# A change to a kernel

A Trainium2 kernel in raw Bass. Each change is traced through the code before it is run; then its result is given, and at the end why.

## The inputs

From the reference program:

~~~python
D_MODEL = 1024
BATCH = 1
SEQ = 128
DEPTH = 1
DEC_BATCH = 1
DEC_SEQ = 2048
PAST_LEN = 128
GRID_W = 64
D_MIX = D_MODEL
D_ATT = D_MIX // 2
D_CONV = D_MIX - D_ATT
HEAD_DIM = 64
V_DIM = 2 * HEAD_DIM
N_ATT_HEADS = D_ATT // V_DIM
CONV_W = 3
ROPE_FREQS = HEAD_DIM // 4
ROPE_BASE = 10000.0
Q_BLOCK = 128
EPS = 1e-6
SPLITS = (D_ATT, D_ATT, D_ATT, D_ATT, D_CONV, D_CONV, D_CONV, D_CONV)
D_IN = sum(SPLITS)
kernel_name = "hymba_diffattn_shortconv_dit_step"
_drawn_inputs = setup_inputs
def setup_inputs(seed: int = 0) -> dict:
    key = jax.random.key(seed)
    ks = jax.random.split(key, 20)
    f = jnp.float32
    nrm = lambda k, s, sc: jax.random.normal(k, s, f) * sc
    return {
        "x_prompt": nrm(ks[0], (BATCH, SEQ, D_MODEL), 1.0),
        "x_sample": nrm(ks[1], (DEC_BATCH, DEC_SEQ, D_MODEL), 1.0),
        "cache_k": nrm(ks[2], (DEC_BATCH, DEPTH, PAST_LEN, N_ATT_HEADS, 2, HEAD_DIM), 1.0),
        "cache_v": nrm(ks[3], (DEC_BATCH, DEPTH, PAST_LEN, N_ATT_HEADS, V_DIM), 1.0),
        "c": nrm(ks[4], (DEC_BATCH, D_MODEL), 1.0),
        "c_ctx": nrm(ks[5], (D_MODEL,), 1.0),
        "norm_w": 1.0 + nrm(ks[6], (DEPTH, D_MODEL), 0.02),
        "w_ada": nrm(ks[7], (DEPTH, D_MODEL, 3 * D_MODEL), 0.5 * D_MODEL ** -0.5),
        "b_ada": nrm(ks[8], (DEPTH, 3 * D_MODEL), 0.02),
        "w_in": nrm(ks[9], (DEPTH, D_MODEL, D_IN), D_MODEL ** -0.5),
        "q_norm_w": 1.0 + nrm(ks[10], (DEPTH, HEAD_DIM), 0.02),
        "k_norm_w": 1.0 + nrm(ks[11], (DEPTH, HEAD_DIM), 0.02),
        "lambda_q1": nrm(ks[12], (DEPTH, HEAD_DIM), 0.1),
        "lambda_k1": nrm(ks[13], (DEPTH, HEAD_DIM), 0.1),
        "lambda_q2": nrm(ks[14], (DEPTH, HEAD_DIM), 0.1),
        "lambda_k2": nrm(ks[15], (DEPTH, HEAD_DIM), 0.1),
        "subln_w": 1.0 + nrm(ks[16], (DEPTH, V_DIM), 0.02),
        "conv_w": nrm(ks[17], (DEPTH, CONV_W, D_CONV), CONV_W ** -0.5),
        "conv_b": nrm(ks[18], (DEPTH, D_CONV), 0.02),
        "w_out": nrm(ks[19], (DEPTH, D_MIX, D_MODEL), D_MIX ** -0.5),
    }
def setup_inputs(seed=0):
    import zlib
    import numpy as np
    out = dict(_drawn_inputs(seed))
    spreads = {}
    factors = {'cache_k': 8.0,
     'cache_v': 8.0,
     'norm_w': 2.843,
     'q_norm_w': 8.0,
     'k_norm_w': 2.739,
     'lambda_q1': 8.0,
     'lambda_k1': 4.597,
     'lambda_q2': 64.0,
     'lambda_k2': 8.0,
     'subln_w': 64.0,
     'conv_b': 26.682}
    for name, (base, spread) in spreads.items():
        noise = np.random.default_rng([zlib.crc32(name.encode()), seed]).standard_normal(out[name].shape)
        drawn = base * np.exp(spread * noise) if base else spread * noise
        out[name] = __import__('jax').numpy.asarray(drawn.astype(out[name].dtype))
    for name, factor in factors.items():
        out[name] = (out[name] * factor).astype(out[name].dtype)
    return out
~~~

## The kernel

This version passes the check below. Parts that the changes do not touch are left out, as marked.

~~~python
import math
from contextlib import ExitStack
import numpy as np
import concourse.bass as bass
from concourse import mybir
F32 = mybir.dt.float32
F32R = mybir.dt.float32r
ALU = mybir.AluOpType
ACT = mybir.ActivationFunctionType
AX = mybir.AxisListType
P = 128
D = 1024
DJ = D // P
SAMPLE, PROMPT, CACHE = 2048, 128, 128
T = SAMPLE + PROMPT
KEYS = SAMPLE + CACHE
KCOLS = KEYS + PROMPT
H = 4
HD = 64
N = 512
NG = -(-T // N)
GW = -(-T // (NG * 64)) * 64
GROUPS = [(g * GW, min(GW, T - g * GW)) for g in range(NG)]
TG = NG - 1
SPLIT = SAMPLE - GROUPS[TG][0]
XG = 256
XGROUPS = [(g * XG, XG) for g in range(SAMPLE // XG)] + [(SAMPLE, PROMPT)]
XN = len(XGROUPS)
KT = KEYS // P
TILES = T // P
EPS = 1e-6
LAM_INIT = 0.8 - 0.6 * math.exp(-0.3 * 0)
BANKS = 5
QK_UNITS = 2 * NG
# ... lines 35 to 44 left out
G0 = T - 3 * P
NT = H * QT
WO0 = 5
def wait(eng, sem, value):
    if isinstance(value, int) and value <= 0:
        return
    eng.wait_ge(sem, value)
def hymba_layer(nc, a):
    spill = {}
    for name, shape in (("k", [H, 2, P, KCOLS]), ("q", [H, 2, P, T]), ("v", [H, P, TILES, P]),
                        ("ga", [H, P, T]), ("cv", [H, 2, P, T]), ("att", [H, P, T])):
        spill[name] = nc.dram_tensor(f"spill_{name}", shape, F32, kind="Internal").ap()
    ctx = ExitStack()
    with ctx:
        def sb(name, shape, dt=F32, c=ctx):
            return c.enter_context(nc.sbuf_tensor(name, shape, dt))
        def sem(name):
            return ctx.enter_context(nc.semaphore(name))
        ps = ctx.enter_context(nc.psum_tensor("ps", [P, 8, N], F32))
        cst = sb("cst", [P, 3, P])
        ident, ones, blk = cst[:, 0], cst[:, 1], cst[:, 2]
        small = sb("small", [P, 67])
        norm_w, qk_w, subln = small[:, 0:8], small[:, 8:10], small[:, 10:11]
# ... lines 68 to 88 stand in the diff
                wad = sb("wad", [P, 4, 4, DJ, P], F32, mctx)
                raw2 = sb("raw2", [P, 2, DJ, P], F32, mctx)
                modr = sb("modr", [P, 16 * P], F32, mctx)
                craw = sb("craw", [P, H * P], F32, mctx)
            with ExitStack() as gctx:
                wga = sb("wga", [P, 2, DJ, T], F32, gctx)
# ... lines 95 to 104 stand in the diff
            e1 = sb("e1", [P, 2, KEYS], F32, bctx)
            e0 = sb("e0", [P, 4, KEYS], F32, bctx)
            with ExitStack() as kctx:
                sb("kpad", [P, P], F32, kctx)
                kp = sb("kp", [P, H, T], F32R, kctx)
            at = sb("at", [P, 2, KT, 2 * P], F32, bctx)
            vb = sb("vb", [P, KT, P], F32, bctx)
            atto = sb("atto", [P, 2, 2 * P], F32, bctx)
# ... lines 113 to 115 left out
            with ExitStack() as pctx:
# ... lines 117 to 124 left out
        with ExitStack() as cctx:
            atr = sb("atr", [P, H, N], F32, cctx)
            csr = sb("csr", [P, 4, N], F32, cctx)
            sb("pad0", [P, 2 * KEYS - 8 * N], F32, cctx)
            mixc0 = sb("mixc0", [P, 2, H, N], F32R, cctx)
            gar = sb("gar", [P, H, N], F32, cctx)
            sb("pad1", [P, 2 * KEYS + 16 * P - 12 * N], F32, cctx)
            cy = sb("cy", [P, 2, N], F32, cctx)
            sb("pad2a", [P, KEYS - 2 * N], F32, cctx)
            yo = sb("yo", [P, 4, N], F32, cctx)
            sb("pad3", [P, KEYS - 4 * N], F32, cctx)
            mixa0 = sb("mixa0", [P, 2, H, N], F32R, cctx)
            sb("pad4", [P, 2 * KEYS - 8 * N], F32, cctx)
            xr0 = sb("xr0", [P, DJ, N], F32, cctx)
            sb("pad5", [P, 2 * KEYS - 8 * N], F32, cctx)
            mixc1 = sb("mixc1", [P, 2, H, N], F32R, cctx)
            mixa1 = sb("mixa1", [P, 2, H, N], F32R, cctx)
            xr1 = sb("xr1", [P, DJ, N], F32, cctx)
        mixc, mixa, xr = (mixc0, mixc1), (mixa0, mixa1), (xr0, xr1)
        xs = scr[:, 0:4096].rearrange("p (b j t) -> p b j t", b=2, j=DJ)
        xt = scr[:, 4096:6144].rearrange("p (i d) -> p i d", i=2)
        dg = scr[:, 6144:6656].rearrange("p (b i t) -> p b i t", b=2, i=2)
        def xbuf(g):
            return xs[:, g % 2, :, 0:XGROUPS[g][1]]
# ... lines 149 to 155 stand in the diff
        ub = scr[:, 7 * N:7 * N + SAMPLE + 2]
        up = scr[:, 7 * N + SAMPLE + 2:7 * N + SAMPLE + 2 + PROMPT + 2]
        g0 = 7 * N + SAMPLE + PROMPT + 4
        gcb = scr[:, g0:g0 + T]
        def useq(tg):
            c0, n = GROUPS[tg]
            return [(ub, c0, slice(0, n))] if tg < TG else [(ub, c0, slice(0, SPLIT)), (up, 0, slice(SPLIT, n))]
        def behind(tg):
            return (GROUPS[tg][0] - 1 if tg else 0), (T if tg == TG else GROUPS[tg][0] + GROUPS[tg][1] - 1)
# ... lines 165 to 176 left out
        gate_tr = sem("gate_tr")
# ... lines 178 to 185 left out
        stored = sem("stored")
        v_stored = [sem(f"v_stored{i}") for i in range(2)]
        q_stored = [sem(f"q_stored{i}") for i in range(2)]
        aux_stored = sem("aux_stored")
        lam_ch = sem("lam_ch")
        lam_e = sem("lam_e")
        sc_ready = sem("sc_ready")
# ... lines 193 to 198 stand in the diff
        xn_ready = sem("xn_ready")
        h32_ready = sem("h32_ready")
        hhi_ready = sem("hhi_ready")
        hlo_ready = sem("hlo_ready")
        w_hi = sem("w_hi")
        w_lo = sem("w_lo")
        z_mm = sem("z_mm")
# ... lines 206 to 209 left out
        q_lo = sem("q_lo")
# ... lines 211 to 269 left out
        V_UNITS = TILES
        QK0 = V_UNITS
        CV0 = V_UNITS + H * QK_UNITS
# ... lines 273 to 277 left out
        def f32(ap):
            return ap.bitcast(F32)
        def r32(ap):
            return ap.bitcast(F32R)
        def v_tiles(g):
            return range(max(0, 2 * g - 3), 2 * g - 1) if g < XN else range(2 * g - 3, TILES)
# ... lines 284 to 287 left out
        def _(sp):
# ... lines 289 to 292 left out
            sp.dma_start(lamv[:], a["lam"]).then_inc(s_const, 16)
# ... lines 294 to 318 left out
            sp.wait_ge(sq_ready, 1)
# ... lines 320 to 323 left out
            for hl, src in ((0, vhi), (1, vlo)):
                sp.dma_start(spill["k"][:, hl, :, T:KCOLS].rearrange("h p t -> p h t"),
# ... lines 326 to 331 left out
            sp.wait_ge(sq_ready, 2)
# ... lines 333 to 336 left out
            for g in range(1, XN + 1):
                if g + 1 < XN:
                    sp.wait_ge(hlo_ready, g)
                    load_xs(g + 1)
                if g + 2 < XN:
                    sp.wait_ge(sq_ready, g + 2)
# ... lines 343 to 349 left out
                if g == XN:
                    sp.wait_ge(hlo_ready, XN)
                    sp.dma_start(scr[:, 0:2 * T], a["rope"]).then_inc(s_rope, 16)
# ... lines 353 to 357 left out
            for h in range(H):
                for u in range(QK_UNITS):
                    c0, n = GROUPS[u % NG]
# ... lines 361 to 372 left out
                    sp.wait_ge(q_hi, QK_UNITS * h + u + 1)
                    if u == NG - 1:
                        sp.dma_start(a["new_k"][h], qt1[u % 2][:, SPLIT:n]).then_inc(aux_stored, 16)
                    sp.wait_ge(q_lo, QK_UNITS * h + u + 1)
                    dst = spill["k"] if u < NG else spill["q"]
                    for hl, src in ((0, qhi), (1, qlo)):
                        sp.dma_start(dst[h, hl, :, c0:c0 + n], src[u % 2][:, 0:n]).then_inc(q_stored[u % 2], 16)
            def load_q(t, head, col):
                for ver in range(2):
                    for hl in range(2):
                        half = HD * (hl ^ ver)
                        sp.dma_start(f32(qb[half:half + HD, t, ver]),
                                     spill["q"][head, hl, :, col:col + P].rearrange("(m d) t -> d m t", m=2))\
                            .then_inc(s_q[t], 16)
            def load_k(head):
                for hl in range(2):
                    for k0, k1, c0 in ((0, SAMPLE, 0), (SAMPLE, KEYS, T)):
                        sp.dma_start(f32(kb[HD * hl:HD * hl + HD, head % 2, :, k0:k1]),
# ... lines 391 to 397 left out
            def load_prompt():
                for head in range(H):
                    for hl in range(2):
                        for ver in range(2):
                            half = HD * (hl ^ ver)
                            sp.dma_start(f32(qp[half:half + HD, ver, 2 * head:2 * head + 2]),
                                         spill["q"][head, hl, :, SAMPLE:T].rearrange("(m d) t -> d m t", m=2))\
                                .then_inc(s_p, 16)
                        sp.dma_start(f32(kp[HD * hl:HD * hl + HD, head, 0:2 * P].rearrange("p (m t) -> p m t", m=2)),
                                     spill["k"][head, hl, :, SAMPLE:T].rearrange("(m d) t -> d m t", m=2))\
# ... lines 408 to 415 left out
            def first_keys(k0, k1, c0, done):
                for hl in range(2):
                    sp.dma_start(f32(kb[HD * hl:HD * hl + HD, 0, :, k0:k1]),
                                 spill["k"][0, hl, :, c0:c0 + k1 - k0].rearrange("(m d) t -> d m t", m=2)).then_inc(done, 16)
            for f in range(H):
                c = CVC + CV * f
                for tg in range(NG):
                    c0, n = GROUPS[tg]
# ... lines 424 to 440 left out
                    if f == H - 1 and tg < TG:
                        if tg == 0:
                            sp.wait_ge(stored, 32 + 32 * NG * f)
                            for i in range(2):
                                sp.wait_ge(v_stored[i], 16 * ((TILES + 1 - i) // 2))
                                sp.wait_ge(q_stored[i], 32 * H * QK_UNITS // 2)
# ... lines 447 to 454 left out
            first_keys(GROUPS[TG][0], SAMPLE, GROUPS[TG][0], s_k)
            first_keys(SAMPLE, KEYS, T, s_k)
# ... lines 457 to 463 left out
            def load_wo(n):
                wait(sp, c_wlo, n - 1)
                sp.dma_start(worw[:, n % 2], a["w_out"][n]).then_inc(c_raw[n % 2], 16)
            def load_att(tg):
                c0, n = GROUPS[tg]
                wait(sp, c_lo, 4 * tg)
# ... lines 470 to 474 left out
            def load_gates(tg):
                c0, n = GROUPS[tg]
                sp.dma_start(gar[:, :, 0:n], spill["ga"][:, :, c0:c0 + n].rearrange("h p t -> p h t")).then_inc(c_ga, 16)
            def load_mix(tg):
                c0, n = GROUPS[tg]
                par = tg % 2
                wait(sp, o_mm, DJ * (tg - 1))
# ... lines 482 to 484 left out
            def load_x(tg):
                c0, n = GROUPS[tg]
                par = tg % 2
                wait(sp, o_used, DJ * (tg - 1))
# ... lines 489 to 517 left out
            for tg in range(NG):
# ... lines 519 to 523 left out
                c0, n = GROUPS[tg]
# ... lines 525 to 530 left out
        def _(pool):
            pool.memset(sc[:], 0.0).then_inc(sc_zero, 1)
            pool.memset(eps[:], EPS).then_inc(zr_ready, 1)
            pool.memset(lamc[:, 0:1], 1.0).then_inc(p_t1, 1)
            pool.wait_ge(s_rope, 16)
            def qk_unit(h, u, unit=True, lo=True):
                k = QK_UNITS * h + u
                b = u % 2
                if unit:
                    n = GROUPS[u % NG][1]
                    t1, t2 = qt1[b][:, 0:n], qt2[b][:, 0:n]
                    cols = slice(GROUPS[u % NG][0], GROUPS[u % NG][0] + n)
                    if u == NG + 1:
                        pool.wait_ge(aux_stored, 16 * (h + 2))
                    pool.wait_ge(z_used, QK0 + k + 1)
                    wait(pool, q_hi, k - 1)
                    wait(pool, q_lo, k - 1)
                    pool.tensor_tensor(t1, qzn[b][:, 0:n], cosT[:, cols], ALU.mult).then_inc(p_t1, 1)
                    pool.wait_ge(sh_ready, k + 1)
                    pool.tensor_tensor(t2, t2, sinT[:, cols], ALU.mult).then_inc(p_t2, 1)
                    pool.wait_ge(p_t1, 1 + k + 1)
                    pool.wait_ge(p_t2, k + 1)
                    pool.tensor_tensor(t1, t1, t2, ALU.add).then_inc(zr_ready, 1)
                if lo:
                    n = GROUPS[(u - 1) % NG][1]
                    pool.wait_ge(q_hi, k)
                    if u > 2 or not isinstance(h, int) or h > 0:
                        pool.wait_ge(q_stored[1 - b], 32 * (5 * h + (u - 3) // 2 + 1))
                    pool.tensor_tensor(r32(qlo[1 - b][:, 0:n]), qt1[1 - b][:, 0:n], qhi[1 - b][:, 0:n], ALU.subtract)\
                        .then_inc(q_lo, 1)
            for u in range(QK_UNITS):
                qk_unit(0, u, lo=u > 0)
            with pool.Fori(1, H) as h:
                for u in range(QK_UNITS):
                    qk_unit(h, u)
            qk_unit(H, 0, unit=False)
# ... lines 567 to 570 left out
            def factors(n, t):
                b = t % 2
                pool.wait_ge(rden_done, n + 1)
                pool.tensor_tensor(stt[:, b, 6, 2:4], stt[:, b, 6, 0:2], lamc[:, :], ALU.mult).then_inc(rl_done, 1)
                pool.wait_ge(rl_done, n + 1)
                pool.tensor_tensor(three(stt[:, b, 7, :]), three(stt[:, b, 3, :]), bc(stt[:, b, 6, 2:4]), ALU.mult)\
                    .then_inc(coef_done, 1)
                pool.wait_ge(coef_done, n + 1)
                for c, k0, k1 in PARTS:
                    pool.tensor_tensor(e1[:, b, k0:k1], e1[:, b, k0:k1],
                                       stt[:, b, 7, 3 + c:4 + c].to_broadcast([P, k1 - k0]), ALU.mult)\
                        .then_inc(e1_done, 1)
                    pool.tensor_tensor(e0[:, t, k0:k1], e0[:, t, k0:k1],
                                       stt[:, b, 7, c:c + 1].to_broadcast([P, k1 - k0]), ALU.mult)\
                        .then_inc(e0_done, 1)
                for i, (k0, k1) in enumerate(((1024, 1536), (1536, KEYS))):
                    pool.wait_ge(e1_done, 3 * n + 1 + 2 * i)
                    pool.wait_ge(e0_done, 3 * n + 1 + 2 * i)
                    add = pool.tensor_tensor(e0[:, t, k0:k1], e0[:, t, k0:k1], e1[:, b, k0:k1], ALU.add)
                add.then_inc(a1_ready, 1)
# ... lines 591 to 596 left out
        def _(pe):
            def spread(g):
                pe.wait_ge(dg_ready, g + 1)
                wait(pe, xn_ready, g - 1)
                for i in range(XGROUPS[g][1] // P):
                    mm = pe.matmul(ps[:, 5 + g % 2, i * P:(i + 1) * P], ones, dg[:, g % 2, i], start=True, stop=True)
                mm.then_inc(sum_mm, 1)
# ... lines 604 to 620 left out
            def columns(out, rhs_of):
                for j in range(DJ):
                    q = 32 * (j % 4)
                    mm = pe.matmul(out[q:q + 32], sc[:, j], rhs_of(j), start=(j < 4), stop=(j >= 4))
# ... lines 625 to 630 left out
            def gate_turn(i):
                n0, cnt = GATES[i]
                pe.wait_ge(gate_cp, i + 1)
                for k in range(cnt):
                    mm = pe.matmul(ps[:, 7, 2 * (n0 + k):2 * (n0 + k) + 2], modg[:, k * P:(k + 1) * P], sel[:],
                                   start=True, stop=True)
                mm.then_inc(gate_tr, 1)
# ... lines 638 to 647 left out
            for g in range(XN):
                for t in range(2 * g, min(2 * g + 2, TILES)):
                    wait(pe, z_used, t - 4)
                    passes(ps[:, t % BANKS, :], lambda l, j: hT[:, l, j, t * P:(t + 1) * P],
                           lambda r, j: w[:, 0:4, r, j, :], (hhi_ready, hlo_ready) if t == 2 * g else None, g + 1)
                    if t == 0:
                        spread(1)
                    elif t == 1 or g > 0 and t == 2 * g and g + 2 < XN:
                        spread(g + 2)
                    if 1 <= g <= 3:
                        if t == 2 * g:
# ... lines 659 to 670 stand in the diff
                if u % NG == 0:
                    pe.wait_ge(w_lo, QKC + 2 * h + u // NG + 1)
                pe.wait_ge(z_used, QK0 + k - 4)
                passes(ps[:, (QK0 + u) % BANKS, 0:n], lambda l, j: w[:, 4 if u < NG else 0, l, j, :],
                       lambda r, j: hT[:, r, j, c0:c0 + n])
                if last:
                    qk_sums(k - 1, (u - 1) % QK_UNITS)
            for u in range(QK_UNITS):
                qk_unit(0, u, last=u > 0)
            with pe.Fori(1, H) as h:
                for u in range(QK_UNITS):
                    qk_unit(h, u)
            qk_sums(H * QK_UNITS - 1, QK_UNITS - 1)
            with pe.Fori(0, H) as f:
                for tg in range(NG):
                    c0, n = GROUPS[tg]
                    for s in range(CV):
# ... lines 688 to 690 left out
                        passes(ps[:, (CV0 + s) % BANKS, 0:n], lambda l, j: w[:, CV_SLOT[s], l, j, :],
# ... lines 692 to 711 left out
            def transposes(n, t, g):
# ... lines 713 to 719 left out
                if g == 1:
                    wait(pe, t_dve, n)
                else:
                    wait(pe, t_act, {0: 4 * n - 1, 2: 4 * n + 1, 3: 4 * n + 2, 4: 4 * n}[g])
# ... lines 724 to 734 left out
            def scores(it, t, out, m, k0, k1):
                for ver in range(2):
                    for c0 in range(k0, k1, N):
                        c1 = min(c0 + N, k1)
# ... lines 739 to 742 left out
            def step(it, t, sc=True, tr=True, tr_last=True, pv=True):
                n = 4 * it + t
                for p in range(4):
                    if sc:
# ... lines 747 to 754 left out
                        wait(pe, exp_done, 4 * n + p - 1)
                        pair = ps[:, 2 * (p % 2):2 * (p % 2) + 2, :].rearrange("p c n -> p (c n)")
                        scores(it, t, pair, p // 2, *PIECES[p % 2]).then_inc(s_pair, 1)
                    if p == 0 and tr_last:
                        if sc or n == NT:
                            pe.wait_ge(expc_done, n)
                        transposes(n - 1 - S_TR, (t - 1 - S_TR) % 4, 4)
                    if pv:
                        half = t % 2
                        b = t // 2
                        if p == 0:
                            pe.wait_ge(s_v[half], (32 if half else 16) * ((it + 3) // 4))
                            if half == 0:
                                pe.wait_ge(t_act, 4 * (n - 3) + 3)
                                wait(pe, att_evac, 2 * it - (2 if t == 0 else 1))
# ... lines 770 to 775 left out
                    if sc and p == 1:
                        wait(pe, expc_done, n)
                        wait(pe, t_act, 4 * (n - S_TR))
# ... lines 779 to 796 left out
            def csums(k, n):
                pe.wait_ge(c_sq, k + 1)
                if k < H:
                    pe.wait_ge(exp_done, 4 * NT)
                    bank = k
                else:
                    bank = 6 + k % 2
# ... lines 804 to 809 left out
                pe.matmul(ps[:, bank, 0:n], ones, csr[:, k % 4, 0:n], start=True, stop=True).then_inc(c_sum, 1)
            def out_half(tg, o, half):
                n = GROUPS[tg][1]
# ... lines 813 to 832 left out
            step(ITS, 0, sc=False)
            for h in range(H):
                csums(h, GROUPS[0][1])
            step(ITS, 1, sc=False, tr=False)
            for o in range(H):
                out_half(0, o, 0)
            step(ITS, 1, sc=False, tr_last=False, pv=False)
            step(ITS, 2, sc=False, tr=False)
            step(ITS, 3, sc=False, tr=False, tr_last=False)
            for tg in range(NG):
                for o in range(DJ):
# ... lines 844 to 846 left out
                    if o in NORM_AT and tg + 1 < NG:
                        csums(H * (tg + 1) + NORM_AT[o], GROUPS[tg + 1][1])
        @block.scalar
        def _(act):
            act.wait_ge(s_const, 48)
            act.wait_ge(sc_zero, 1)
            act.activation(sc[:, :, 0:2], c_in.rearrange("p (j v) -> p j v", v=2), ACT.Silu).then_inc(sc_ready, 1)
            act.wait_ge(lam_ch, 2)
            act.activation(lamt[:, 2:4], lamt[:, 0:2], ACT.Exp).then_inc(lam_e, 1)
# ... lines 856 to 858 left out
            def v_hi(t):
# ... lines 860 to 864 left out
                act.activation(vout[t % 2], ps[:, t % BANKS, :], ACT.Copy).then_inc(z_used, 1)
            def x_square(g):
                act.wait_ge(s_xt, 16 * (g + 1))
                for i in range(XGROUPS[g][1] // P):
                    sq = act.activation(xt[:, i], xt[:, i], ACT.Square, accum_out=xss[:, g, i:i + 1])
                sq.then_inc(sq_ready, 1)
            def mod_copy(hf):
                act.wait_ge(mod_mm, hf + 1)
                act.activation(modr[:, hf * N:(hf + 1) * N], ps[:, hf, :], ACT.Copy).then_inc(mod_cp, 1)
            def gate_copy(i):
                n0, cnt = GATES[i]
                act.wait_ge(gate_mm, i + 1)
                wait(act, gate_tr, i)
                act.activation(modg[:, 0:cnt * P], ps[:, 7, 0:cnt * P], ACT.Copy).then_inc(gate_cp, 1)
            def x_root(g):
                m = XGROUPS[g][1] // P
                act.wait_ge(sq_ready, g + 1)
                act.activation(xsd[:, g, 0:m], xss[:, g, 0:m], ACT.Sqrt, scale=1.0 / D, bias=eps[:]).then_inc(std_ready, 1)
# ... lines 883 to 895 left out
            for g in range(XN):
# ... lines 897 to 902 left out
                for j in range(DJ):
                    hm = act.activation(xbuf(g)[:, j], xbuf(g)[:, j], ACT.Identity,
                                        scale=mult[:, j, v:v + 1], bias=mod[:, j, v:v + 1])
# ... lines 906 to 911 left out
                if g + 2 < XN:
# ... lines 913 to 920 left out
            for t in v_tiles(XN):
                v_hi(t)
            for i in range(2):
                act.wait_ge(v_stored[i], 16 * ((TILES + 1 - i) // 2))
            act.wait_ge(aux_stored, 16)
            def qk_unit(h, u, sq=True, root=True, hi=True):
                k = QK_UNITS * h + u
                b = u % 2
                if sq:
# ... lines 930 to 942 stand in the diff
                if u == 6:
                    act.wait_ge(z_mm, QK0 + QK_UNITS * h + NG)
                    w_split(QKC + 2 * h + 2, 0, 4, 3 + h)
                if hi:
                    n = GROUPS[(u - 2) % NG][1]
                    act.wait_ge(zr_ready, 1 + k - 1)
                    if u > 3 or not isinstance(h, int) or h > 0:
                        act.wait_ge(q_stored[b], 32 * (5 * h + (u - 4) // 2 + 1))
                    act.activation(r32(qhi[b][:, 0:n]), qt1[b][:, 0:n], ACT.Copy).then_inc(q_hi, 1)
            for u in range(QK_UNITS):
                qk_unit(0, u, root=u > 0, hi=u > 1)
            with act.Fori(1, H - 1) as h:
                for u in range(QK_UNITS):
                    qk_unit(h, u)
            for u in range(QK_UNITS):
                qk_unit(H - 1, u)
# ... lines 959 to 962 left out
            qk_unit(H, 0, sq=False)
            act.wait_ge(z_used, CV0)
            w_split(CVC + 3, CV_RAW[3], CV_SLOT[3], 7)
            qk_unit(H, 1, sq=False, root=False)
            act.wait_ge(q_lo, H * QK_UNITS)
            def conv(f, last):
# ... lines 969 to 971 left out
                for tg in range(NG):
                    n = GROUPS[tg][1]
                    for s in range(2):
                        act.wait_ge(z_mm, CV0 + CV_UNITS * f + CV * tg + s + 1)
                        act.wait_ge(z_used, CV0 + CV_UNITS * f + CV * (tg - 1) + s + 1)
                        act.activation(sig[:, s, 0:n], ps[:, (CV0 + s) % BANKS, 0:n], ACT.Sigmoid).then_inc(sig_ready, 1)
# ... lines 978 to 985 left out
            def prompt_exp():
                act.wait_ge(pr_v, 2)
                act.activation(ep[:], ep[:], ACT.Exp).then_inc(pr_a, 1)
# ... lines 989 to 991 left out
            def prompt_out():
# ... lines 993 to 995 left out
                act.dma_start(spill["att"][:, :, SAMPLE:T].rearrange("h p t -> p h t"),
# ... lines 997 to 1000 left out
            def tr_act(n, t, g):
                j0, cnt = TGROUPS[g]
                act.wait_ge(t_mm, 5 * n + g + 1)
                if g == 0 and t % 2 == 0:
                    wait(act, pv_mm, n - 2)
                act.activation(at[:, t // 2, j0:j0 + cnt, (t % 2) * P:(t % 2 + 1) * P],
                               trbank(g).rearrange("p (j q) -> p j q", j=cnt), ACT.Copy).then_inc(t_act, 1)
            def att_out(it, t):
                pb = t // 2
                act.wait_ge(pv_mm, 4 * it + t + 1 - S_PV)
                wait(act, att_stored[pb], 16 * (it - 1))
# ... lines 1012 to 1022 left out
            def scale_first(n, t):
                act.wait_ge(coef_done, n + 1)
                act.activation(e1[:, t % 2, 0:1024], e1[:, t % 2, 0:1024], ACT.Copy,
                               scale=stt[:, t % 2, 7, 3:4]).then_inc(e1a_done, 1)
            def step(it, t, sc=True, tr=True, tr_last=True, out=True, scale=True, after=False):
                n = 4 * it + t
                b = t % 2
                for p in range(4):
                    m, c = p // 2, p % 2
                    if sc and p == 3:
                        act.wait_ge(mxc_done, n + 1)
                        wait(act, a1_ready, n - 1)
                        for mc in range(2):
                            dst = e0[:, t] if mc == 0 else e1[:, b]
                            em = act.activation(dst[:, SAMPLE:KEYS], ps[:, 4, mc * P:(mc + 1) * P], ACT.Exp,
                                                bias=stt[:, b, 0, 3 * mc + 2:3 * mc + 3],
# ... lines 1039 to 1042 left out
                    if sc:
                        act.wait_ge(mx_done, 4 * n + p + 1)
                        if p == 0:
                            wait(act, t_mm, 5 * (n - 3))
                        if p == 2:
                            wait(act, a_ready, n - 1)
                        dst = e0[:, t] if m == 0 else e1[:, b]
                        act.activation(dst[:, c * 1024:(c + 1) * 1024],
                                       ps[:, 2 * c:2 * c + 2, :].rearrange("p c n -> p (c n)"), ACT.Exp,
                                       bias=stt[:, b, 0, 3 * m + c:3 * m + c + 1],
# ... lines 1053 to 1057 left out
                    if scale and p == 1:
# ... lines 1059 to 1066 left out
                if sc:
                    act.wait_ge(gm_done, n + 1)
                    for m in range(2):
                        fm = act.activation(stt[:, b, 3, 3 * m:3 * m + 3], stt[:, b, 0, 3 * m:3 * m + 3], ACT.Exp,
                                            scale=-1.0, bias=stt[:, b, 5, 2 + m:3 + m])
                    fm.then_inc(f_done, 1)
            def square(tg, h):
                n = GROUPS[tg][1]
# ... lines 1075 to 1077 left out
                wait(act, c_y1, k - 3)
                act.activation(csr[:, k % 4, 0:n], atr[:, h, 0:n], ACT.Square).then_inc(c_sq, 1)
            def root(tg, h):
                n = GROUPS[tg][1]
                k = H * tg + h
                act.wait_ge(c_sum, k + 1)
                bank = k if tg == 0 else 6 + k % 2
                act.activation(csr[:, k % 4, 0:n], ps[:, bank, 0:n], ACT.Sqrt, scale=1.0 / P, bias=eps[:])\
                    .then_inc(c_std, 1)
            def mix_hi(tg, h):
                n = GROUPS[tg][1]
                k = H * tg + h
                act.wait_ge(c_y2, k + 1)
                wait(act, o_mm, DJ * (tg - 1))
                act.activation(mixa[tg % 2][:, 0, h, 0:n], cy[:, k % 2, 0:n], ACT.Copy).then_inc(c_hi, 1)
            for it in range(4):
                for t in range(4):
                    n = 4 * it + t
                    step(it, t, tr=n >= S_TR, tr_last=n > S_TR, out=n >= S_OUT and t % 2 == 1, scale=n >= 1)
# ... lines 1097 to 1107 left out
            step(ITS, 0, sc=False, out=False, after=True)
            for h in range(H):
                root(0, h)
            step(ITS, 1, sc=False, out=False, scale=False)
            att_out(ITS, 1)
            step(ITS, 2, sc=False, tr=False, out=False, scale=False)
# ... lines 1114 to 1122 left out
                    if h >= 2:
                        mix_hi(tg, h - 2)
        @block.vector
        def _(dve):
            dve.wait_ge(s_const, 48)
            dve.tensor_reduce(sel[:], ident.rearrange("p (g c) -> p c g", g=4)[:, 0:2], AX.X, ALU.add)\
                .then_inc(sel_ready, 1)
            for i in range(2):
# ... lines 1131 to 1138 stand in the diff
            dve.tensor_scalar(lamc[:, 1:2], lamt[:, 4:5], -LAM_INIT, None, ALU.add).then_inc(lam_ch, 1)
            def cache_lo(i):
                dve.wait_ge(hi_ready, i + 1)
                dve.tensor_tensor(r32(vlo), craw[:], vhi, ALU.subtract).then_inc(lo_ready, 1)
            cache_lo(0)
            def w_split(c, buf, slot, src=raw):
                dve.wait_ge(w_hi, c + 1)
                dve.tensor_tensor(w[:, slot, 1], src[:, buf], f32(w[:, slot, 0]), ALU.subtract).then_inc(w_lo, 1)
            def x_recip(g):
                m = XGROUPS[g][1] // P
                dve.wait_ge(std_ready, g + 1)
                dve.reciprocal(xrs[:, g, 0:m], xsd[:, g, 0:m]).then_inc(rstd_ready, 1)
                dve.wait_ge(rstd_ready, g + 1)
                wait(dve, sum_mm, g - 1)
                for i in range(m):
                    dm = dve.tensor_scalar(dg[:, g % 2, i], ident, xrs[:, g, i:i + 1], None, ALU.mult)
                dm.then_inc(dg_ready, 1)
            def normalize(g):
                n = XGROUPS[g][1]
                dve.wait_ge(s_x[g % 2], 16 * (g // 2 + 1))
                dve.wait_ge(sum_mm, g + 1)
                x = xbuf(g)
                dve.tensor_tensor(x, x, ps[:, 5 + g % 2, 0:n].rearrange("p (o t) -> p o t", o=1).to_broadcast([P, DJ, n]),
                                  ALU.mult).then_inc(xn_ready, 1)
            def gate_add(i):
                n0, cnt = GATES[i]
                dve.wait_ge(gate_tr, i + 1)
                cols = slice(16 + n0, 16 + n0 + cnt)
                dve.tensor_tensor(mod[:, cols], ps[:, 7, 2 * n0:2 * (n0 + cnt)].rearrange("p (n v) -> p n v", v=2),
                                  b_ada[:, cols].rearrange("p (n o) -> p n o", o=1).to_broadcast([P, cnt, 2]), ALU.add)\
# ... lines 1169 to 1173 left out
            dve.tensor_tensor(mod[:, 0:16], ps[:, 7, 0:32].rearrange("p (n v) -> p n v", v=2),
                              b_ada[:, 0:16].rearrange("p (n o) -> p n o", o=1).to_broadcast([P, 16, 2]), ALU.add)\
                .then_inc(mod_ch, 1)
            dve.wait_ge(mod_ch, 1)
            dve.tensor_scalar(mult[:], mod[:, 8:16], 1.0, None, ALU.add).then_inc(mod_ch, 1)
            dve.wait_ge(mod_ch, 2)
            dve.tensor_tensor(mult[:], mult[:], norm_w.rearrange("p (n o) -> p n o", o=1).to_broadcast([P, DJ, 2]),
                              ALU.mult).then_inc(mod_ch, 1)
# ... lines 1182 to 1184 left out
            for g in range(XN):
# ... lines 1186 to 1190 left out
                dve.tensor_tensor(hT[:, 1, :, c0:c0 + n], x, f32(hT[:, 0, :, c0:c0 + n]), ALU.subtract)\
                    .then_inc(hlo_ready, 1)
                if g == 0:
                    x_recip(1)
                if g + 1 < XN:
                    normalize(g + 1)
                if g + 2 < XN:
                    x_recip(g + 2)
                if g == 1:
                    w_split(4, 0, 4)
# ... lines 1201 to 1214 stand in the diff
                dve.scalar_tensor_tensor(zn, ps[:, (QK0 + u) % BANKS, 0:n], qks[:, comp:comp + 1], rs,
                                         ALU.mult, ALU.mult).then_inc(z_used, 1)
                wait(dve, zr_ready, k)
                dve.wait_ge(z_used, QK0 + k + 1)
                dve.tensor_copy(tick[:], eps[:])
                dve.stream_shuffle(qt2[b][:, 0:n], zn, [i ^ 16 for i in range(32)]).then_inc(sh_ready, 1)
                if u == 1:
# ... lines 1222 to 1234 stand in the diff
                    w_split(CVC + 2, CV_RAW[2], CV_SLOT[2])
            dve.wait_ge(p_t1, 1 + H * QK_UNITS)
            dve.wait_ge(sh_ready, H * QK_UNITS)
            w_split(CVC + 3, CV_RAW[3], CV_SLOT[3])
            w_split(CVC + 4, CV_RAW[4], CV_SLOT[4])
            dve.wait_ge(q_lo, H * QK_UNITS)
            for i in range(2):
                dve.wait_ge(q_stored[i], 32 * H * QK_UNITS // 2)
# ... lines 1243 to 1245 left out
            def conv_tap(f, tg, i):
                base = 4 + 6 * (NG * f + tg)
                dve.wait_ge(cvc, base + i)
                for seq, o, cols in useq_behind(tg):
                    u = seq[:, o + i:o + i + cols.stop - cols.start]
                    if i == 0:
                        tap = dve.tensor_scalar(cc_[:, cols], u, cw[:, 0:1], cw[:, 3:4], ALU.mult, ALU.add)
                    else:
                        tap = dve.scalar_tensor_tensor(cc_[:, cols], u, cw[:, i:i + 1], cc_[:, cols], ALU.mult, ALU.add)
                tap.then_inc(cvc, 1)
            def conv_gate(f, tg):
# ... lines 1257 to 1259 left out
                dve.tensor_tensor(cc_[:, 0:c1 - c0], cc_[:, 0:c1 - c0], gcb[:, c0:c1], ALU.mult).then_inc(cvc, 1)
# ... lines 1261 to 1266 left out
            def conv_lo(f, tg):
# ... lines 1268 to 1270 left out
                dve.tensor_tensor(r32(clo[:, 0:c1 - c0]), cc_[:, 0:c1 - c0], chi[:, 0:c1 - c0], ALU.subtract)\
# ... lines 1272 to 1278 left out
            def conv(f, last):
# ... lines 1280 to 1283 left out
                for tg in range(NG):
                    c0, n = GROUPS[tg]
                    z0 = CV0 + CV_UNITS * f + CV * tg
                    z = [ps[:, (CV0 + s) % BANKS, 0:n] for s in range(CV)]
                    dve.wait_ge(sig_ready, 2 * (NG * f + tg) + 1)
                    dve.wait_ge(aux_stored, 16 * (1 + H) + 16 * (NG * f + tg))
                    dve.tensor_tensor(gs[:, 0:n], z[0], sig[:, 0, 0:n], ALU.mult).then_inc(z_used, 1)
                    dve.wait_ge(sig_ready, 2 * (NG * f + tg) + 2)
                    g = gcb[:, c0:c0 + n]
                    dve.tensor_tensor(g, z[1], sig[:, 1, 0:n], ALU.mult).then_inc(z_used, 1)
                    dve.wait_ge(z_mm, z0 + 3)
                    dve.wait_ge(z_used, z0 + 2)
                    dve.tensor_tensor(g, z[2], g, ALU.mult).then_inc(z_used, 1)
# ... lines 1297 to 1302 left out
                    for seq, o, cols in useq(tg):
                        um = dve.tensor_tensor(seq[:, o + 1:o + 1 + cols.stop - cols.start], z[4][:, cols], ccs[:, cols],
                                               ALU.mult)
# ... lines 1306 to 1326 left out
            def prompt_shift():
                dve.wait_ge(pr_v, 1)
                dve.tensor_tensor(maps(ep[:]), scores_p, wide(stp[:, 0]), ALU.subtract).then_inc(pr_v, 1)
            def prompt_den():
                dve.wait_ge(pr_a, 1)
                dve.tensor_reduce(stp[:, 1], maps(ep[:]), AX.X, ALU.add).then_inc(pr_v, 1)
            def prompt_coef():
                dve.wait_ge(pr_v, 3)
                dve.reciprocal(stp[:, 2], stp[:, 1]).then_inc(pr_v, 1)
                dve.wait_ge(pr_v, 4)
                dve.tensor_tensor(stp[:, 3].rearrange("p (h m) -> p h m", m=2),
                                  stp[:, 2].rearrange("p (h m) -> p h m", m=2),
                                  lamc[:].rearrange("p (o m) -> p o m", o=1).to_broadcast([P, H, 2]), ALU.mult)\
                    .then_inc(pr_v, 1)
            def prompt_scale():
                dve.wait_ge(pr_v, 5)
                dve.tensor_tensor(maps(ep[:]), maps(ep[:]), wide(stp[:, 3]), ALU.mult).then_inc(pr_v, 1)
            def prompt_add():
                dve.wait_ge(pr_v, 6)
                dve.tensor_tensor(ap_[:].rearrange("p (h t) -> p h t", h=H), eh[:, :, 0], eh[:, :, 1], ALU.add)\
# ... lines 1347 to 1349 left out
            def wo_lo(n):
                dve.wait_ge(c_whi, n + 1)
                dve.tensor_tensor(wo[:, n, 1], worw[:, n % 2], f32(wo[:, n, 0]), ALU.subtract).then_inc(c_wlo, 1)
            def tr_dve(n, t):
                j0, cnt = TGROUPS[3]
                dve.wait_ge(t_mm, 5 * n + 4)
                if t % 2 == 0:
                    wait(dve, pv_mm, n - 2)
                dve.tensor_copy(at[:, t // 2, j0:j0 + cnt, (t % 2) * P:(t % 2 + 1) * P],
                                trbank(3).rearrange("p (j q) -> p j q", j=cnt)).then_inc(t_dve, 1)
            def combine(n, t):
                k0, k1 = PIECES[0]
                dve.wait_ge(e1a_done, n + 1)
                dve.scalar_tensor_tensor(e0[:, t, k0:k1], e0[:, t, k0:k1], stt[:, t % 2, 7, 0:1],
                                         e1[:, t % 2, k0:k1], ALU.mult, ALU.add).then_inc(a_ready, 1)
# ... lines 1365 to 1368 left out
            def step(it, t, sc=True, den=True, comb=True, tr_last=True):
                n = 4 * it + t
                b = t % 2
                for p in range(4):
                    m, c = p // 2, p % 2
                    if sc:
                        dve.wait_ge(s_pair, 4 * n + p + 1)
                        if p == 0:
                            wait(dve, coef_done, n - 1)
# ... lines 1378 to 1391 left out
                    if p == 0 and den:
                        dve.wait_ge(f_done, n)
                        dve.tensor_tensor(stt[:, 1 - b, 4, :], stt[:, 1 - b, 3, :], stt[:, 1 - b, 1, :], ALU.mult)\
                            .then_inc(fz_done, 1)
                    if p == 0 and den:
                        dve.wait_ge(fz_done, n)
                        dve.tensor_reduce(stt[:, 1 - b, 5, 0:2], three(stt[:, 1 - b, 4, :]), AX.X, ALU.add)\
                            .then_inc(den_done, 1)
                    if p == 0 and den:
                        dve.wait_ge(den_done, n)
                        dve.reciprocal(stt[:, 1 - b, 6, 0:2], stt[:, 1 - b, 5, 0:2]).then_inc(rden_done, 1)
                    if p == 3 and sc:
# ... lines 1404 to 1407 left out
                    if sc and p == 2:
# ... lines 1409 to 1417 left out
            def norm(tg, h, mine=False):
                n = GROUPS[tg][1]
                k = H * tg + h
                rs, y = csr[:, k % 4, 0:n], cy[:, k % 2, 0:n]
# ... lines 1422 to 1424 left out
                dve.reciprocal(rs, rs).then_inc(c_rs, 1)
                dve.wait_ge(c_rs, k + 1)
                dve.scalar_tensor_tensor(y, atr[:, h, 0:n], sublns[:], rs, ALU.mult, ALU.mult).then_inc(c_y1, 1)
# ... lines 1428 to 1432 left out
                dve.tensor_tensor(y, y, gar[:, h, 0:n], ALU.mult).then_inc(c_y2, 1)
# ... lines 1434 to 1437 left out
            def mix_lo(tg, h):
                n = GROUPS[tg][1]
                k = H * tg + h
                dve.wait_ge(c_hi, k + 1)
                dve.tensor_tensor(mixa[tg % 2][:, 1, h, 0:n], cy[:, k % 2, 0:n], f32(mixa[tg % 2][:, 0, h, 0:n]),
                                  ALU.subtract).then_inc(c_lo, 1)
# ... lines 1444 to 1450 left out
            step(ITS, 0, sc=False)
            step(ITS, 1, sc=False, den=False, comb=False)
# ... lines 1453 to 1456 left out
            step(ITS, 2, sc=False, den=False, comb=False)
            norm(0, 2, mine=True)
            norm(0, 3, mine=True)
            for tg in range(NG):
                c0, n = GROUPS[tg]
                for o in range(DJ):
# ... lines 1463 to 1466 left out
                    wait(dve, o_st[o % 4], 16 * (2 * tg + o // 4))
                    for v, cols in ((0, slice(0, n)),) if tg < TG else ((0, slice(0, SPLIT)), (1, slice(SPLIT, n))):
                        ym = dve.scalar_tensor_tensor(yo[:, o % 4, cols], ps[:, k % 4, cols], mod[:, 16 + o, v:v + 1],
                                                      xr[tg % 2][:, o, cols], ALU.mult, ALU.add)
# ... lines 1471 to 1491 left out
def _constants():
    blk = np.zeros((P, P), np.float32)
# ... lines 1494 to 1544 left out
~~~

## The check

Each version is built for the chip and then run in the instruction-level simulator with its race detector on. The run must end, and the outputs must be finite and agree with the reference within bounds. A version can fail by a data race, a semaphore race, a deadlock, NaN or inf, wrong values, a read of memory that it has not written, or a refusal by the build. The simulator fills memory that was never written with NaN and refuses most reads of bytes that still belong to an earlier tile. The race detector takes semaphore waits and drains, with what follows from them, as order. Queue order serves between TensorE's matmuls and transposes, except in the row-tile case below; on another engine it does not order a compute instruction's write after an earlier compute instruction's read, whatever the distance. It also counts as data races, when nothing orders them, two engines on one PSUM bank and 32-partition quadrant, reads included; two matmuls from different row tiles of one tiling mode into one bank and quadrant; and two Pool instructions in which different Q7 cores both read or both write the same 16 partitions, the cores being counted from each operand's start partition. A wait on an engine's compute instruction covers its earlier compute instructions. Most reads of SBUF or PSUM bytes last written under another tensor's name are refused, padding included.

## Change 1, to the kernel above

~~~diff
--- before.py
+++ after.py
@@ -68,21 +68,25 @@
         taps, b_ada = small[:, 11:27], small[:, 27:51]
         c_in = small[:, 51:67]
         eps = sb("eps", [P, 1])
-        sc = sb("sc", [P, DJ, 32])
         sel = sb("sel", [P, 2])
         xss = sb("xss", [P, XN, 2])
         xsd = sb("xsd", [P, XN, 2])
         xrs = sb("xrs", [P, XN, 2])
-        modg = sb("modg", [P, 3 * P])
         mod = sb("mod", [P, 24, 2])
         mult = sb("mult", [P, DJ, 2])
-        lamv = sb("lamv", [P, 4, HD])
-        lamj = sb("lamj", [P, 2, HD])
         lamt = sb("lamt", [P, 6])
         lamc = sb("lamc", [P, 2])
         sublns = sb("sublns", [P, 1])
         qks = sb("qks", [P, 2])
         tick = sb("tick", [P, 1])
+        with ExitStack() as ectx:
+            sc = sb("sc", [P, DJ, 32], F32, ectx)
+            modg = sb("modg", [P, 3 * P], F32, ectx)
+            lamv = sb("lamv", [P, 4, HD], F32, ectx)
+            lamj = sb("lamj", [P, 2, HD], F32, ectx)
+        with ExitStack() as ectx:
+            qsl = sb("qsl", [P, 2, GW], F32R, ectx)
+        sb("qslpad", [P, 1024])
         cw = sb("cw", [P, 4])
         with ExitStack() as actx:
             with ExitStack() as mctx:
@@ -95,10 +99,14 @@
             hT = sb("hT", [P, 2, DJ, T], F32R, actx)
             with ExitStack() as qctx:
                 sb("pad2", [P, 2, 2, DJ, P], F32, qctx)
-                qx = sb("qx", [P, 8, N], F32, qctx)
+                qx = sb("qx", [P, 9, GW], F32, qctx)
             w = sb("w", [P, 5, 2, DJ, P], F32R, actx)
             raw = sb("raw", [P, 2, DJ, P], F32, actx)
-            scr = sb("scr", [P, 8000], F32, actx)
+            with ExitStack() as sctx:
+                scr = sb("scr", [P, 8000], F32, sctx)
+            sb("padq", [P, 2 * T + 5 * N], F32, actx)
+            qsh = sb("qsh", [P, 2, GW], F32R, actx)
+            blkr = sb("blkr", [P, P], F32R, actx)
         with ExitStack() as bctx:
             kb = sb("kb", [P, 2, 2, KEYS], F32R, bctx)
             qb = sb("qb", [P, 4, 2, 2, P], F32R, bctx)
@@ -149,7 +157,8 @@
         vhi, vlo = scr[:, 6656:7168], scr[:, 7168:7680]
         vout = [vhi, vlo]
         cosT, sinT = scr[:, 0:T], scr[:, T:2 * T]
-        qsq, qhi, qlo = ([scr[:, 2 * T + (2 * i + b) * N:2 * T + (2 * i + b + 1) * N] for b in range(2)] for i in range(3))
+        qhi, qlo = ([scr[:, 2 * T + (2 * i + b) * N:2 * T + (2 * i + b + 1) * N] for b in range(2)] for i in range(2))
+        qsq, qr2 = scr[:, 2 * T + 4 * N:2 * T + 5 * N], qx[:, 8]
         qrs, qzn, qt1, qt2 = ([qx[:, 2 * i + b] for b in range(2)] for i in range(4))
         sig = scr[:, 0:2 * N].rearrange("p (b n) -> p b n", b=2)
         gs, ccs, cc_, chi, clo = (scr[:, i * N:(i + 1) * N] for i in range(2, 7))
@@ -193,6 +202,13 @@
         mod_mm = sem("mod_mm")
         mod_ch = sem("mod_ch")
         sq_ready = sem("sq_ready")
+        sq_hi = sem("sq_hi")
+        sq_all = sem("sq_all")
+        sq_lo = sem("sq_lo")
+        ln_ready = sem("ln_ready")
+        r2_ready = sem("r2_ready")
+        half_vr2 = sem("half_vr2")
+        blk_ready = sem("blk_ready")
         sum_mm = sem("sum_mm")
         std_ready = sem("std_ready")
         rstd_ready = sem("rstd_ready")
@@ -659,12 +675,14 @@
                             gate_chunk(g - 1)
                         else:
                             gate_turn(g - 1)
+            pe.wait_ge(blk_ready, 1)
             def qk_sums(k, u):
                 n = GROUPS[u % NG][1]
-                pe.wait_ge(sq_ready, XN + k + 1)
-                wait(pe, std_ready, XN + k - 1)
-                pe.matmul(ps[:, 5 + (XN + u) % 2, 0:n], blk, qsq[u % 2][:, 0:n], start=True, stop=True)\
-                    .then_inc(sum_mm, 1)
+                bank = ps[:, 5 + (XN + u) % 2, 0:n]
+                pe.wait_ge(sq_lo, k + 1)
+                wait(pe, half_vr2, k - 1)
+                pe.matmul(bank, blkr[:], qsh[:, u % 2, 0:n], start=True, stop=False)
+                pe.matmul(bank, blkr[:], qsl[:, u % 2, 0:n], start=False, stop=True).then_inc(sum_mm, 1)
             def qk_unit(h, u, last=True):
                 c0, n = GROUPS[u % NG]
                 k = QK_UNITS * h + u
@@ -930,13 +948,22 @@
                     n = GROUPS[u % NG][1]
                     act.wait_ge(z_mm, QK0 + k + 1)
                     act.wait_ge(sum_mm, XN + k - 1)
-                    act.activation(qsq[b][:, 0:n], ps[:, (QK0 + u) % BANKS, 0:n], ACT.Square).then_inc(sq_ready, 1)
+                    z = ps[:, (QK0 + u) % BANKS, 0:n]
+                    act.activation(qsh[:, b, 0:n], z, ACT.Square).then_inc(sq_hi, 1)
+                    wait(act, sq_lo, k)
+                    act.activation(qsq[:, 0:n], z, ACT.Square).then_inc(sq_all, 1)
                 if root:
                     n = GROUPS[(u - 1) % NG][1]
                     act.wait_ge(sum_mm, XN + k)
                     act.wait_ge(z_used, QK0 + k - 2)
-                    act.activation(qrs[1 - b][:, 0:n], ps[:, 5 + (XN + u - 1) % 2, 0:n], ACT.Sqrt,
-                                   scale=1.0 / HD, bias=eps[:]).then_inc(std_ready, 1)
+                    rs = qrs[1 - b][:, 0:n]
+                    act.activation(rs, ps[:, 5 + (XN + u - 1) % 2, 0:n], ACT.Ln, scale=1.0 / HD, bias=eps[:])\
+                        .then_inc(ln_ready, 1)
+                    act.wait_ge(ln_ready, k)
+                    act.activation(rs, rs, ACT.Exp, scale=-0.5).then_inc(std_ready, 1)
+                    act.wait_ge(std_ready, XN + k)
+                    act.wait_ge(rstd_ready, XN + k - 1)
+                    act.activation(qr2[:, 0:n], rs, ACT.Square, scale=(0.5 / HD) ** 0.5).then_inc(r2_ready, 1)
                 if u == 1 and sq:
                     act.wait_ge(z_mm, QK0 + QK_UNITS * h)
                     w_split(QKC + 2 * h + 1, 1, 0, 2 + h)
@@ -1131,8 +1158,8 @@
                 dve.tensor_tensor_reduce(lamj[:, i], lamv[:, 2 * i], lamv[:, 2 * i + 1], 1.0, 0.0, ALU.mult, ALU.add,
                                          lamt[:, i:i + 1]).then_inc(lam_ch, 1)
             dve.tensor_scalar(sublns[:], subln, 1.0 - LAM_INIT, None, ALU.mult).then_inc(lam_ch, 1)
-            dve.tensor_scalar(qks[:, 0:1], qk_w[:, 0:1], HD ** -0.5, None, ALU.mult).then_inc(lam_ch, 1)
-            dve.tensor_copy(qks[:, 1:2], qk_w[:, 1:2]).then_inc(lam_ch, 1)
+            dve.tensor_scalar(qks[:, 0:1], qk_w[:, 0:1], -HD ** -0.5, None, ALU.mult).then_inc(lam_ch, 1)
+            dve.tensor_scalar(qks[:, 1:2], qk_w[:, 1:2], -1.0, None, ALU.mult).then_inc(lam_ch, 1)
             dve.wait_ge(lam_e, 1)
             dve.tensor_tensor(lamt[:, 4:5], lamt[:, 3:4], lamt[:, 2:3], ALU.subtract).then_inc(lam_ch, 1)
             dve.wait_ge(lam_ch, 6)
@@ -1201,14 +1228,28 @@
                 if 2 <= g <= 4:
                     gate_add(g - 2)
             dve.wait_ge(lam_ch, 7)
-            def qk_unit(h, u):
+            dve.wait_ge(gate_tr, 3)
+            dve.tensor_copy(blkr[:], blk).then_inc(blk_ready, 1)
+            def square_lo(k, u):
+                n = GROUPS[u % NG][1]
+                dve.wait_ge(sq_hi, k + 1)
+                dve.wait_ge(sq_all, k + 1)
+                wait(dve, sum_mm, XN + k - 1)
+                dve.tensor_tensor(qsl[:, u % 2, 0:n], qsq[:, 0:n], f32(qsh[:, u % 2, 0:n]), ALU.subtract)\
+                    .then_inc(sq_lo, 1)
+            def qk_unit(h, u, ahead=True):
                 n = GROUPS[u % NG][1]
                 comp = 1 - u // NG
                 k = QK_UNITS * h + u
                 b = u % 2
                 rs, zn = qrs[b][:, 0:n], qzn[b][:, 0:n]
-                dve.wait_ge(std_ready, XN + k + 1)
-                dve.reciprocal(rs, rs).then_inc(rstd_ready, 1)
+                if ahead:
+                    square_lo(k + 1, (u + 1) % QK_UNITS)
+                dve.wait_ge(r2_ready, k + 1)
+                dve.scalar_tensor_tensor(qr2[:, 0:n], ps[:, 5 + (XN + u) % 2, 0:n], HD * EPS, qr2[:, 0:n],
+                                         ALU.add, ALU.mult).then_inc(half_vr2, 1)
+                dve.wait_ge(half_vr2, k + 1)
+                dve.scalar_tensor_tensor(rs, qr2[:, 0:n], -1.5, rs, ALU.add, ALU.mult).then_inc(rstd_ready, 1)
                 dve.wait_ge(rstd_ready, XN + k + 1)
                 wait(dve, p_t1, k)
                 wait(dve, sh_ready, k - 1)
@@ -1222,13 +1263,14 @@
                     w_split(QKC + 2 * h + 1, 1, 0)
                 if u == 6:
                     w_split(QKC + 2 * h + 2, 0, 4)
+            square_lo(0, 0)
             for u in range(QK_UNITS):
                 qk_unit(0, u)
             with dve.Fori(1, H - 1) as h:
                 for u in range(QK_UNITS):
                     qk_unit(h, u)
             for u in range(QK_UNITS):
-                qk_unit(H - 1, u)
+                qk_unit(H - 1, u, ahead=u < QK_UNITS - 1)
                 if u == 7:
                     w_split(CVC + 1, 1, CV_SLOT[1])
                 if u == 8:
~~~

### Trace

1. Hunks in order.
- Hunk 1: `sc`, `modg`, `lamv`, `lamj` share a scope; `qsl` reuses its start; `qslpad` reserves 1024 floats.
- Hunk 2: `qx` goes from `[P, 8, N]` to `[P, 9, GW]`; `qsh` and `blkr` alias the end of `scr`.
- Hunk 3: `qhi`, `qlo`, `qsq` move; `qsq` becomes single; `qr2 = qx[:, 8]`.
- Hunk 4: seven new semaphores.
- Hunk 5 (PE): `qk_sums` is two F32R matmuls into banks 5/6.
- Hunk 6 (ACT): two squares, then Ln, Exp and Square.
- Hunk 7: `qks` is negated.
- Hunk 8 (DVE): `blkr` copy, `square_lo`, a Newton step.
- Hunk 9: `square_lo(0, 0)` first, no `ahead` on the last unit.

2. Constants: T = 2176, NG = 5, GW = 7*64 = 448. Groups start at 0, 448, 896, 1344, 1792, the last 384 wide. QK_UNITS = 10, so the units are k = 0..39, and parity of u equals parity of k.

3. Hunk 1: does `qsl` overwrite live data? The first scope holds 256+384+256+128 = 1024 floats; `qsl` takes 896, covering `sc`, `modg`, `lamv`. PE reads `sc` and `modg` up to the last gate turn. `modg` holds three chunks and the eight gate chunks go in three turns, so `dve.wait_ge(gate_tr, 3)` covers both. DVE's own reads of `lamv` are covered by `lam_ch` 7. `qslpad` keeps later addresses where they were. Closed.

4. Hunk 2, `scr` end: `padq` is 4352+2560 = 6912 floats; `qsh` is 6912..7808; `blkr` 7808..7936, inside 8000. `qsh` covers parts of `vhi`/`vlo`, whose stores ACT awaits with `v_stored` and `aux_stored`. `gcb` spans 5764..7940 and is written later, after the DVE waits for all `q_lo` and `q_stored`; the last sums precede those. `blkr` is written before `blk_ready`. Closed.

5. Hunk 3: `qhi` 4352..5376, `qlo` 5376..6400, `qsq` 6400..6912. `xt`, `dg` and the start of `vhi` lay there; the PE, ACT and DVE uses of `xt` and `dg` precede the first unit's `z_mm`/`q_hi` chain, and ACT awaits the stores of `vhi` as in step 4. Stores of q are waited for with `q_stored` before `ub` and `gcb` are written. Closed.

6. `qsh`, `qsq`, `qsl` turnover. ACT at k waits `sum_mm` XN+k-1, so unit k-2's sums are done, and those waited for `sq_lo` k-1. `qsq` is guarded by `wait(act, sq_lo, k)`. `square_lo` for k waits `sum_mm` XN+k-1 before rewriting its half of `qsl`. First, middle and last trips agree.

7. Banks 5/6 and `qr2`. PE at k waits `half_vr2` k-1, so DVE has read unit k-2's bank. That read followed `r2_ready`, hence ACT's Ln. ACT rewrites `qr2` for unit k-1 after `rstd_ready` XN+k-1, the consumer of unit k-2. `qrs[1-b]` is guarded by `z_used` QK0+k-2. Two-matmul groups open with `start=True` and nothing else enters the bank between. Closed.

8. Deadlock? DVE's unit k first needs `sq_all` k+2. ACT gives it at the start of its unit k+1, needing `z_mm` QK0+k+2 and `sum_mm` XN+k. PE sums of k-1 need `sq_lo` k, already given. Root of k then needs `sq_lo` k+1, also given. When DVE stops after unit 37 for the CVC+1 split, `sq_lo` stands at 39, enough for ACT's unit 39. No cycle appears.

9. Values. exp(-0.5 ln v) is y; `qr2` is 0.5*y*y/64; times (sum + 64*EPS) gives 0.5*v*y*y. Subtracting 1.5 and multiplying by y gives the negative of the Newton result, and `qks` is negated. v is positive. Closed.

10. Hunk 2 again: what does the new `qx` packing do to the aliasing with `w`? `pad2` is 4096 floats, which is `w` slots 0 and 1. `qx` begins at slot 2. Old layout in floats of `qx`: `qrs` 0..1024, `qzn` 1024..2048, `qt1` and `qt2` 2048..4096. So slot 2 hi was exactly `qrs`, slot 2 lo exactly `qzn`, slot 3 `qt1`/`qt2`. New layout: `qrs` 0..896, `qzn` 896..1792, `qt1[0]` 1792..2240, `qt1[1]` 2240..2688, `qt2` 2688..3584, `qr2` 3584..4032. `qt1[0]` now has 256 floats in slot 2's lo half.

11. Who writes slot 2 at the end of the qk phase? `CV_SLOT` is in lines left out. The guards identify it: slot 4 takes CVC; slots 1 and 0 are the ones outside `qx` for CVC+1 and CVC+2. For CVC+3, ACT waits only `z_used` CV0 (last reader of `qrs`), and DVE waits `p_t1` 1+40 and `sh_ready` 40 (last readers of `qzn`). That is a guard for slot 2 only: in slot 3 ACT would overwrite `qt1` while unit 39's hi copy still had to read it. So CVC+3 goes to slot 2 and CVC+4 to slot 3.

12. ACT's hi write, `qx` 0..1024, now touches `qzn[0]` 896..1024, last holding unit 38. Is Pool's read of it done? In `qk_unit(H, 0, sq=False)` the hi part waits `zr_ready` 1+40-1 = 40, the add of unit 38, later than Pool's multiply from `qzn[0]`. DVE's shuffle of 38 precedes `z_used` of 39. Closed.

13. DVE's lo write, `qx` 1024..2048, covers `qt1[0]` 1792..2048, unit 38. Its readers: ACT's hi copy of 38, which precedes ACT's `w_split(CVC + 3, ...)` and so the `w_hi` that DVE awaits; closed. The other is Pool's `pool.tensor_tensor(r32(qlo[1 - b]...), qt1[1 - b]..., ALU.subtract)` of unit 38, issued at the end of Pool's unit 39, after its multiply, second multiply and add.

14. Is that read before DVE's write? DVE waits `p_t1` 41, incremented by unit 39's multiply, which stands before the subtract in Pool's stream, and `sh_ready` 40, its own. `w_hi` comes from ACT, whose printed waits before the split (`zr_ready` 40, `z_used` CV0) also precede the subtract. Pool's subtract itself waits `q_hi` 39, given by the hi copy just before ACT's split, so it runs beside the split. `dve.wait_ge(q_lo, H * QK_UNITS)` stands only after both `w_split` calls. The old layout did not need it earlier, since `qt1` was wholly in slot 3.

15. Could the raw load order it? SP's load of CVC+3's source is in lines left out; only if issued after SP's `q_lo` 39 wait would the path close. That raw buffer is freed when CVC+1's split ends after unit 37, so no printed need delays it. On the printed lines the write after read is unordered.

16. The slot 3 split, CVC+4: ACT waits all `q_lo` before `conv`, so `qt1[0]`'s tail, `qt2` and `qr2` are finished with. Closed.

17. Weighing: synchronisation of the new arithmetic holds, and the numbers should agree. The remaining fault is the repacked `qx`: `qt1[0]` leaks into slot 2, which DVE fills with CVC+3's low part while Pool may still read unit 38. Forecast: a data race in SBUF between DVE's write of `w` and Pool's read of `qt1[0]`. The residual doubt is the unseen load order and the slot table.

Verdict before the run: it fails with a data race (chance of passing: 27 in 100).

### Result

The version failed with a data race.

~~~text
RaceCondition: Single-core race (core 0)
READ(qx) without proper synchronization with prior op WRITE(w) which is DVE instruction #327, but this READ is only synchronized with DVE instructions through #326.
Prior Instruction I-8043 : DVE TensorTensor wait:S[w_hi]>=16 out=[dt.float32r@w_set+5120:[[10240, 128], [1, 1024]]] in=[dt.float32@raw_set+1024:[[2048, 128], [1, 1024]], dt.float32@w_set+4096:[[10240, 128], [1, 1024]]] op=AluOpType.subtract  update:S[w_lo]++1
Current Instruction I-1334 :  PL TensorTensor wait:S[q_stored0]>=R[Pool_tmp_1331] out=[dt.float32r@scr_set+5376:[[8000, 128], [1, 448]]] in=[dt.float32@qx_set+1792:[[4032, 128], [1, 448]], dt.float32@scr_set+4352:[[8000, 128], [1, 448]]] op=AluOpType.subtract  update:S[q_lo]++1
~~~

## Trying a fix

Steps 13 and 14 found this: the DVE write at `w_set+5120` is CVC+3's low part in slot 2, and the Pool read at `qx_set+1792` is `qt1[0]` of unit 38. The split must wait for `q_lo` 39, that unit's subtract.

~~~diff
--- before.py
+++ after.py
@@ -1278,4 +1278,5 @@
             dve.wait_ge(p_t1, 1 + H * QK_UNITS)
             dve.wait_ge(sh_ready, H * QK_UNITS)
+            dve.wait_ge(q_lo, H * QK_UNITS - 1)
             w_split(CVC + 3, CV_RAW[3], CV_SLOT[3])
             w_split(CVC + 4, CV_RAW[4], CV_SLOT[4])
~~~

The 39th `q_lo` increment is the reported Pool subtract, so the DVE write now follows it. That subtract needs `q_hi` 39, which ACT gives before its CVC+3 split, and nothing from the waiting DVE split, so no cycle appears. `qt1[1]` starts at 2240, inside slot 3, whose split follows `q_lo` 40 through ACT. What remains is a fault hidden in left-out lines or in the new arithmetic, neither of which looks likely. Chance of passing: 85 in 100.

The patched version passed the check.

The run confirms that the named pair was the fault and that a wait for `q_lo` 39 closes it; the patched version was not run on a chip. It cures the fault and keeps the whole change, giving up only the overlap of DVE's CVC+3 split with Pool's unit 38 subtract. The same wait in ACT before its CVC+3 split would also serve, through `w_hi`. That slot 3's split follows `q_lo` 40 rests on left-out ACT lines.

## Why change 1 failed

The deciding rule comes from the check: on overlapping bytes, a write on one engine needs a semaphore path from an earlier read on another. `p_t1` 41 reaches only a Pool instruction that stands before the read. The old 8 by 512 layout put `qt1` wholly in slot 3, and so protected the same lines. A chip would be exposed too (not run): the Trainium skill's overview states that the engines are unsynchronized, so Pool can subtract from weight data and store a wrong `qlo`.

The trace in hindsight. Steps 10, 13 and 14 decided the case, and they hold. Step 11 inferred the slot from guards because `CV_SLOT` is left out; the message's `w_set+5120`, which is 2*2048+1024, confirms slot 2. Step 15 left SP's load order open; the message settles that no such path orders the pair. Steps 3 and 5 leaned partly on unprinted gate and load lines. The patched version keeps the layout and every wait of the change and adds one wait, so its passing run supports steps 6 to 9 on turnover, deadlock and values.

To carry over. When scratch buffers that alias weight slots are repacked at a new stride, recompute which slot half each buffer touches, and check every refill of that half against the buffer's last reader on each engine.
